# A change to a kernel

A Trainium2 kernel in raw Bass. Each change is traced through the code before it is run; then its result is given, and at the end why.

## The inputs

From the reference program:

~~~python
D_MODEL = 1024
BATCH = 1
SEQ = 512
DEPTH = 2
GRID_W = 64
CTX_LEN = 256
N_MIXERS = 2
N_RET = (DEPTH + 1) // 2
N_MLA = DEPTH // 2
EPS = 1e-6
ROPE_BASE = 10000.0
RET_HEADS = 4
RET_DK = D_MODEL // RET_HEADS
RET_DV = 2 * RET_DK
RET_VW = RET_HEADS * RET_DV
RET_CHUNK = 128
RET_IN = 2 * D_MODEL + 3 * RET_VW
MLA_HEADS = 8
MLA_NOPE = 128
MLA_ROPE = 64
MLA_QK = MLA_NOPE + MLA_ROPE
MLA_V = 128
MLA_Q_RANK = 384
MLA_KV_RANK = 256
MLA_IN = MLA_Q_RANK + MLA_KV_RANK + MLA_ROPE
ATTN_BLOCK = 128
N_EXPERTS = 64
TOP_K = 8
N_GROUPS = 8
TOPK_GROUPS = 4
EXPERT_FF = 256
SHARED_FF = 256
ROUTED_SCALE = 2.5
kernel_name = 'hybrid_retention_mla_moe_dit'
~~~

The reference program's inputs, by name, type and shape:

~~~text
x: float32 [1, 512, 1024]
c: float32 [1, 1024]
ctx: float32 [1, 256, 1024]
c_ctx: float32 [1024]
ada_w: float32 [2, 1024, 6144]
ada_b: float32 [2, 6144]
norm_mix: float32 [2, 1024]
norm_ffn: float32 [2, 1024]
ret_w_in: float32 [1, 1024, 8192]
ret_decay_f: float32 [1, 4]
ret_decay_b: float32 [1, 4]
ret_w_o: float32 [1, 2048, 1024]
mla_w_in: float32 [1, 1024, 704]
mla_q_a_norm: float32 [1, 384]
mla_w_q_b: float32 [1, 384, 1536]
mla_kv_a_norm: float32 [1, 256]
mla_w_kv_b: float32 [1, 256, 2048]
mla_q_norm: float32 [1, 192]
mla_k_norm: float32 [1, 192]
mla_w_o: float32 [1, 1024, 1024]
router_w: float32 [2, 1024, 64]
router_bias: float32 [2, 64]
exp_w_gu: float32 [2, 64, 1024, 512]
exp_w_down: float32 [2, 64, 256, 1024]
sh_w_gu: float32 [2, 1024, 512]
sh_w_down: float32 [2, 256, 1024]
~~~

## The kernel

This version passes the check below. Parts that the changes do not touch are left out, as marked.

~~~python
from contextlib import ExitStack
import numpy as np
import concourse.bass as bass
from concourse import mybir
ALU = mybir.AluOpType
ACT = mybir.ActivationFunctionType
AX_X = mybir.AxisListType.X
F32 = mybir.dt.float32
F32R = mybir.dt.float32r
BF16 = mybir.dt.bfloat16
U32 = mybir.dt.uint32
I32 = mybir.dt.int32
P = 128
D = 1024
KD = D // P
SEQ, CTX = 512, 256
TC, TL = CTX // P, SEQ // P
T = TC + TL
GRID_W = 64
EPS = 1e-6
H, DK, DV = 4, 256, 512
VW = H * DV
MH, NOPE, ROPE, MV = 8, 128, 64, 128
# ... lines 24 to 27 left out
FF = 256
ROUTED_SCALE = 2.5
NC = 512
# ... lines 31 to 34 left out
class Kit:
# ... lines 36 to 39 left out
    def sem(self, name):
        self.n += 1
        self.sems.append(self.nc.alloc_semaphore(f"{name}_{self.n}"))
        return self.sems[-1]
# ... lines 44 to 47 left out
    def sb(self, ctx, name, shape, dt=F32):
        self.n += 1
        return ctx.enter_context(self.nc.sbuf_tensor(f"{name}_{self.n}", shape, dt))
# ... lines 51 to 56 stand in the diff
    W = 6 * D
    RING = 4
    groups = W // NC // RING
    with ExitStack() as ctx:
        cond = k.sb(ctx, "cond", [P, 2, KD])
        silu = k.sb(ctx, "silu", [P, KD, 2])
        ring = k.sb(ctx, "ring", [P, RING, KD, NC])
        bias = k.sb(ctx, "bias", [2, depth * W])
        rows = k.sb(ctx, "rows", [2, depth * W])
        acc = k.ps(ctx, "acc", [P, RING, NC])
        cond_in, bias_in, silu_ready = k.sem("cond_in"), k.sem("bias_in"), k.sem("silu_ready")
        w_in = [k.sem(f"ada_w_in{j}") for j in range(RING)]
        slot_free, bank_free = k.sem("slot_free"), k.sem("bank_free")
        product, rows_ready, rows_out = k.sem("product"), k.sem("rows_ready"), k.sem("rows_out")
        block = ctx.enter_context(nc.Block())
# ... lines 72 to 87 left out
        def _(act):
            act.wait_ge(cond_in, 32)
            act.activation(silu[:].rearrange("p k s -> p s k"), cond[:], ACT.Silu).then_inc(silu_ready, 1)
        @block.tensor
        def _(pe):
            pe.wait_ge(silu_ready, 1)
            with pe.Fori(0, depth * groups) as g:
                for j in range(RING):
                    pe.wait_ge(w_in[j], 16 * (g + 1))
                    pe.wait_ge(bank_free, RING * g + j + 1)
                    for kk in range(KD):
                        mm = pe.matmul(acc[0:2, j, :], silu[:, kk, :], ring[:, j, kk, :],
                                       start=(kk == 0), stop=(kk == KD - 1))
                        if kk == KD - 1:
                            mm.then_inc(product, 1)
        @block.vector
        def _(dve):
            dve.sem_inc(bank_free, RING)
            dve.wait_ge(bias_in, 16)
            with dve.Fori(0, depth * groups) as g:
                for j in range(RING):
                    dve.wait_ge(product, RING * g + j + 1)
                    at = bass.ds((g * RING + j) * NC, NC)
                    dve.tensor_tensor(rows[:, at], acc[0:2, j, :], bias[:, at], ALU.add).then_inc(rows_ready, 1)
# ... lines 112 to 118 stand in the diff
    streams = sorted({int(t >= TC) for t in tiles})
    with ExitStack() as ctx:
        gain = k.sb(ctx, "gain", [P, D])
        scale = k.sb(ctx, "scale", [P, 2, D])
# ... lines 123 to 128 left out
        h = k.sb(ctx, "h", [P, 2, D])
        turned = k.ps(ctx, "turned", [P, 2, D])
# ... lines 131 to 137 stand in the diff
        def _(sp):
            if x_dram is not None:
                sp.dma_start(x_sb[:, 0:TC], x_dram[0].rearrange("b (t p) d -> p (b t) d", p=P)).then_inc(x_in, 16)
                sp.dma_start(x_sb[:, TC:T], x_dram[1].rearrange("b (t p) d -> p (b t) d", p=P)).then_inc(x_in, 16)
            sp.dma_start(gain[:], norm_w.partition_broadcast(P)).then_inc(rows_in, 16)
# ... lines 143 to 153 left out
        def _(act):
            if x_dram is not None:
                act.wait_ge(x_in, 32)
            for i, t in enumerate(tiles):
                if i:
                    act.wait_ge(squares, i)
                act.activation(square[:], x_sb[:, t], ACT.Square, accum_out=ms[:, t:t + 1]).then_inc(squares, 1)
            act.wait_ge(ms_ready, 1)
            act.activation(root[:, t0:T], mse[:, t0:T], ACT.Sqrt).then_inc(root_ready, 1)
            for i, t in enumerate(tiles):
                act.wait_ge(h_turned, i + 1)
                act.activation(hT[:, :, i * P:(i + 1) * P], turned[:, i % 2].rearrange("p (k m) -> p k m", k=KD),
# ... lines 166 to 171 stand in the diff
            dve.wait_ge(squares, n)
            dve.tensor_scalar(mse[:, t0:T], ms[:, t0:T], 1.0 / D, EPS, ALU.mult, ALU.add).then_inc(ms_ready, 1)
# ... lines 174 to 176 left out
            dve.wait_ge(scale_ready, len(streams))
            for i, t in enumerate(tiles):
                s = int(t >= TC)
                if i >= 2:
                    dve.wait_ge(h_turned, i - 1)
                    if h_dram is not None:
                        dve.wait_ge(h_out[i % 2], 16 * (i // 2))
# ... lines 184 to 195 stand in the diff
def reached(s, i):
# ... lines 197 to 207 stand in the diff
        tri = k.sb(ctx, "tri", [P, 2, P])
        dec = k.sb(ctx, "dec", [P, 2, H])
# ... lines 210 to 217 stand in the diff
        gate = x_sb[:].rearrange("p t (s n) -> p s t n", s=2)
# ... lines 219 to 227 left out
        qk_ps = [bank[:, 0], bank[:, 1]]
        vg_ps = [bank[:, 2], bank[:, 3]]
        turn_ps = [bank[:, 4], bank[:, 5]]
# ... lines 231 to 237 stand in the diff
        lg_step, tri_done, table_ready = k.sem("lg_step"), k.sem("tri_done"), k.sem("table_ready")
        scored, probs_ready = k.sem("scored"), k.sem("probs_ready")
# ... lines 240 to 248 stand in the diff
                sp.dma_start(cos[:], c["ret_cos"].rearrange("p (t a b n) -> p t a b n", t=TL, a=2, b=2)).then_inc(const_in, 16)
                sp.dma_start(sin[:], c["ret_sin"].rearrange("p (t a b n) -> p t a b n", t=TL, a=2, b=2)).then_inc(const_in, 16)
                sp.dma_start(rel[:], c["ret_rel"].rearrange("p (s n) -> p s n", s=2)).then_inc(const_in, 16)
                sp.dma_start(tri[:], c["ret_tri"].rearrange("p (s n) -> p s n", s=2)).then_inc(const_in, 16)
# ... lines 253 to 283 stand in the diff
                    pe.wait_ge(probs_ready, T * h + i - 1 + 1)
                js = range(TC) if i < TC else range(T)
# ... lines 286 to 299 left out
            def turn_o(h, i):
                pe.wait_ge(o_ready, T * h + i + 1 + 1)
                if i >= 2:
                    pe.wait_ge(oT_ready, T * h + i - 1 + 1)
                for j in range(4):
                    mm = pe.transpose(turn_ps[i % 2][:, j * P:(j + 1) * P], o[:, i % 2, j * P:(j + 1) * P], ident[:])
# ... lines 306 to 332 stand in the diff
                        scores(h, i + 1)
# ... lines 334 to 337 left out
        @block.scalar
# ... lines 339 to 371 stand in the diff
                        act.wait_ge(y_done, n + 1)
                        act.wait_ge(squares, n + 1)
                        act.activation(square[:], y_ps[s], ACT.Square, accum_out=ss[:, s:s + 1]).then_inc(squares, 1)
# ... lines 375 to 419 stand in the diff
                    if i >= 2:
# ... lines 421 to 438 left out
                for i in range(T):
# ... lines 440 to 454 left out
                    else:
# ... lines 456 to 512 stand in the diff
# ... lines 513 to 515 left out
    GU = 3
    streams = sorted({int(t >= TC) for t in tiles})
    with ExitStack() as ctx:
        w_gu = k.sb(ctx, "sh_gu", [P, KD, 2 * FF])
        w_down = k.sb(ctx, "sh_down", [P, K2, D])
        gate = k.sb(ctx, "gate", [P, 2, D])
# ... lines 522 to 524 left out
        gated = k.sb(ctx, "gated", [P, 2, D])
# ... lines 526 to 528 left out
        before = k.sb(ctx, "before", [P, P], BF16)
# ... lines 530 to 565 left out
        gu_ps = [bank[:, 2 + g] for g in range(GU)]
        turn_ps = bank[:, 5, 0:FF]
        y_ps = bank[:, 6:8].rearrange("p b n -> p (b n)")
        gu_in, down_in, gate_in = k.sem("gu_in"), k.sem("down_in"), k.sem("gate_in")
        gu_done, silu_ready, prod_ready, prod_turned, prodT_ready, y_done, gated_ready, x_ready = (
            k.sem(x) for x in ("gu_done", "silu_ready", "prod_ready", "prod_turned", "prodT_ready", "y_done", "gated_ready", "x_ready"))
# ... lines 572 to 575 left out
        block = ctx.enter_context(nc.Block())
        @block.sync
        def _(sp):
            sp.dma_start(rw[:], a["router_w"][layer].rearrange("(k p) e -> p k e", p=P)).then_inc(const_in, 16)
            sp.dma_start(bias[:], a["router_bias"][layer].partition_broadcast(P)).then_inc(const_in, 16)
            sp.dma_start(lower[:], c["lower"].rearrange("p (g f) -> p g f", g=NG)).then_inc(const_in, 16)
            sp.wait_ge(made, 1)
            sp.dma_start(book.table_dram.rearrange("(p b) o -> p (b o)", p=P), nowhere[:]).then_inc(table_zeroed, 16)
            sp.dma_start(w_gu[:], a["sh_w_gu"][layer].rearrange("(k p) n -> p k n", p=P)).then_inc(gu_in, 16)
            sp.dma_start(w_down[:], a["sh_w_down"][layer].rearrange("(k p) n -> p k n", p=P)).then_inc(down_in, 16)
            for s in streams:
                sp.dma_start(gate[:, s], mod_dram[s, layer][5 * D:6 * D].partition_broadcast(P)).then_inc(gate_in, 16)
            sp.wait_ge(expert_ready, 1)
            sp.dma_start(book.expert_dram, expert_i[:]).then_inc(expert_out, 16)
            sp.wait_ge(expert_out, 16)
# ... lines 591 to 753 left out
def experts(k, ident, layer, book, h_dram, y_dram):
    nc, a = k.nc, k.a
    K2 = FF // P
    HK = KD // 2
    with ExitStack() as ctx:
        raw_gu = k.sb(ctx, "raw_gu", [P, 2, HK, 2 * FF])
        raw_down = k.sb(ctx, "raw_down", [P, K2, D])
        gu_hi = k.sb(ctx, "gu_hi", [P, 2, KD, 2 * FF], F32R)
        gu_lo = k.sb(ctx, "gu_lo", [P, 2, KD, 2 * FF], F32R)
        down_hi = k.sb(ctx, "down_hi", [P, 2, K2, D], F32R)
        down_lo = k.sb(ctx, "down_lo", [P, 2, K2, D], F32R)
# ... lines 765 to 770 left out
        xT_hi = k.sb(ctx, "xT_hi", [P, 2, D], F32R)
        xT_lo = k.sb(ctx, "xT_lo", [P, 2, D], F32R)
        act_g = k.sb(ctx, "act_g", [P, FF])
        prod = k.sb(ctx, "prod", [P, FF])
        prodT_hi = k.sb(ctx, "prodT_hi", [P, FF], F32R)
        prodT_lo = k.sb(ctx, "prodT_lo", [P, FF], F32R)
        y = k.sb(ctx, "y", [P, 2, D])
        bank = k.ps(ctx, "bank", [P, 8, NC])
        turn_ps = bank[:, 0:2].rearrange("p b n -> p (b n)")
        gu_ps = [bank[:, 2], bank[:, 3]]
        small_ps = bank[:, 4, 0:FF]
        y_ps = bank[:, 6:8].rearrange("p b n -> p (b n)")
# ... lines 783 to 792 left out
        turned, xT_hi_ready, xT_ready, gu_done, silu_ready, prod_ready = (
            k.sem(x) for x in ("turned", "xT_hi_ready", "xT_ready", "gu_done", "silu_ready", "prod_ready"))
        prod_turned, prodT_hi_ready, prodT_ready, y_done, y_ready = (
            k.sem(x) for x in ("prod_turned", "prodT_hi_ready", "prodT_ready", "y_done", "y_ready"))
        block = ctx.enter_context(nc.Block())
# ... lines 798 to 827 left out
        def _(pool):
# ... lines 829 to 868 left out
            pool.sem_inc(passed, 1)
# ... lines 870 to 879 stand in the diff
                    pe.wait_ge(xT_ready, 2 * i + j)
                for kk in range(KD):
                    mm = pe.transpose(turn_ps[:, kk * P:(kk + 1) * P], rows[:, j, kk * P:(kk + 1) * P], ident[:])
                mm.then_inc(turned, 1)
            def gate_up(i, j):
# ... lines 885 to 887 left out
                for kk in range(KD):
# ... lines 889 to 895 stand in the diff
                for kk in range(K2):
                    mm = pe.transpose(small_ps[:, kk * P:(kk + 1) * P], prod[:, kk * P:(kk + 1) * P], ident[:])
                mm.then_inc(prod_turned, 1)
            def down(i, j):
# ... lines 900 to 903 left out
                for half in range(2):
# ... lines 905 to 911 stand in the diff
            for way in range(2):
                mm = pe.transpose(small_ps[:, way * book.blocks:(way + 1) * book.blocks], table_f[:, way],
                                  ident[0:book.blocks, 0:book.blocks])
# ... lines 915 to 1023 left out
def combine(k, layer, x_sb, tiles, book, y_dram, mod_dram):
# ... lines 1025 to 1027 left out
    RING = 4
    streams = sorted({int(t >= TC) for t in tiles})
    with ExitStack() as ctx:
        gate = k.sb(ctx, "gate", [P, 2, D])
        picked = k.sb(ctx, "picked", [P, RING, HALF, D])
        acc = k.sb(ctx, "acc", [P, D])
        gate_in, added = k.sem("gate_in"), k.sem("added")
        picked_in = [k.sem(f"picked_in{r}") for r in range(RING)]
        block = ctx.enter_context(nc.Block())
# ... lines 1037 to 1039 left out
        def _(sp):
            for s in streams:
                sp.dma_start(gate[:, s], mod_dram[s, layer][5 * D:6 * D].partition_broadcast(P)).then_inc(gate_in, 16)
            for t in range(n):
                for s in range(2):
                    m = 2 * t + s
                    if m >= RING:
                        sp.wait_ge(added, STEPS * ((m - RING) // 2) + HALF * (s + 1))
                    sp.dma_start(picked[:, m % RING], y_rows[t, s]).then_inc(picked_in[m % RING], 16)
# ... lines 1049 to 1073 left out
        self.slot = k.sb(ctx, "slot", [P, n, TOPK], U32)
# ... lines 1075 to 1083 left out
        h_dram = nc.dram_tensor(f"h_{layer}", [n * P, D], F32).ap()
        with ExitStack() as normed:
            hT = k.sb(normed, "hT", [P, KD, n * P])
# ... lines 1087 to 1099 left out
        w = k.sb(ctx, "w_in", [P, KD, MLA_IN])
# ... lines 1101 to 1103 left out
        cos = k.sb(ctx, "cos", [P, TL, 2, 2, ROPE // 4])
        sin = k.sb(ctx, "sin", [P, TL, 2, 2, ROPE // 4])
# ... lines 1106 to 1113 left out
        turn_ps = [bank[:, 4:6].rearrange("p b n -> p (b n)"), bank[:, 6:8].rearrange("p b n -> p (b n)")]
        w_in, rows_in = k.sem("w_in"), k.sem("rows_in")
        product, copied, squared = k.sem("product"), k.sem("copied"), k.sem("squared")
# ... lines 1117 to 1124 left out
        block = ctx.enter_context(nc.Block())
        @block.sync
        def _(sp):
            for half in range(2):
                ks = slice(half * KD // 2, (half + 1) * KD // 2)
                sp.dma_start(w[:, ks], a["mla_w_in"][0].rearrange("(k p) n -> p k n", p=P)[:, ks]).then_inc(w_in, 16)
            sp.dma_start(gq[:], a["mla_q_a_norm"][0].partition_broadcast(P)).then_inc(rows_in, 16)
            sp.dma_start(gkv[:], a["mla_kv_a_norm"][0].partition_broadcast(P)).then_inc(rows_in, 16)
            sp.dma_start(gkr[:], a["mla_k_norm"][0, NOPE:QK].partition_broadcast(P)).then_inc(rows_in, 16)
            sp.dma_start(cos[:], c["mla_cos"].rearrange("p (t a b n) -> p t a b n", t=TL, a=2, b=2)).then_inc(rows_in, 16)
            sp.dma_start(sin[:], c["mla_sin"].rearrange("p (t a b n) -> p t a b n", t=TL, a=2, b=2)).then_inc(rows_in, 16)
# ... lines 1136 to 1205 left out
def latent_up(k, qaT, kvaT, q_sb, kv_sb, rq, rk):
    nc, a = k.nc, k.a
    KQ, KK = QR // P, KVR // P
# ... lines 1209 to 1216 left out
        product, copied, squared, reduced = k.sem("product"), k.sem("copied"), k.sem("squared"), k.sem("reduced")
        mean_ready, root_ready, step = k.sem("mean_ready"), k.sem("root_ready"), k.sem("step")
        items = [("q", t) for t in range(TL)] + [("kv", t) for t in range(T)]
        block = ctx.enter_context(nc.Block())
        @block.sync
        def _(sp):
            sp.dma_start(wq[:], a["mla_w_q_b"][0].rearrange("(k p) n -> p k n", p=P)).then_inc(wq_in, 16)
            sp.dma_start(wkv[:], a["mla_w_kv_b"][0].rearrange("(k p) n -> p k n", p=P)).then_inc(wkv_in, 16)
# ... lines 1225 to 1287 left out
        cos = k.sb(ctx, "cos", [P, TL, 2, 2, ROPE // 4])
        sin = k.sb(ctx, "sin", [P, TL, 2, 2, ROPE // 4])
# ... lines 1290 to 1309 left out
        top_step, inv_step, attended, oT_ready = k.sem("top_step"), k.sem("inv_step"), k.sem("attended"), k.sem("oT_ready")
        block = ctx.enter_context(nc.Block())
# ... lines 1312 to 1317 left out
        def _(sp):
            sp.dma_start(gqn[:], a["mla_q_norm"][0, 0:NOPE].partition_broadcast(P)).then_inc(rows_in, 16)
            sp.dma_start(gqr[:], a["mla_q_norm"][0, NOPE:QK].partition_broadcast(P)).then_inc(rows_in, 16)
            sp.dma_start(gkn[:], a["mla_k_norm"][0, 0:NOPE].partition_broadcast(P)).then_inc(rows_in, 16)
            sp.dma_start(cos[:], c["mla_cos"].rearrange("p (t a b n) -> p t a b n", t=TL, a=2, b=2)).then_inc(rows_in, 16)
            sp.dma_start(sin[:], c["mla_sin"].rearrange("p (t a b n) -> p t a b n", t=TL, a=2, b=2)).then_inc(rows_in, 16)
# ... lines 1324 to 1338 left out
                    def head(x, lo, hi):
                        return x[:, :, bass.ds(h, 1), lo:hi].rearrange("p t o n -> p t (o n)")
# ... lines 1341 to 1513 left out
def latent_attention(k, ident, x_sb, mod_dram):
    with ExitStack() as ctx:
        oT = k.sb(ctx, "oT", [P, MH, SEQ])
        with ExitStack() as heads:
# ... lines 1518 to 1521 left out
            with ExitStack() as low:
                qaT = k.sb(low, "qaT", [P, QR // P, SEQ])
                kvaT = k.sb(low, "kvaT", [P, KVR // P, T * P])
                with ExitStack() as h:
                    hT = k.sb(h, "hT", [P, KD, T * P])
                    norm_modulate(k, ident, 1, 0, k.a["norm_mix"][1], mod_dram, list(range(T)), x_sb=x_sb, hT=hT)
# ... lines 1528 to 1534 stand in the diff
# ... lines 1535 to 1540 left out
    def rope(rot_dim):
        ang = np.stack(angles(rot_dim), 1).astype(np.float32)
        cos = np.repeat(np.cos(ang)[:, :, None, :], 2, axis=2)
        sin = np.sin(ang)[:, :, None, :] * np.array([-1, 1], np.float32)[None, None, :, None]
# ... lines 1545 to 1557 left out
def build(nc, a, consts, out, dbg=None):
    k = Kit(nc, a, consts)
    mod_dram = nc.dram_tensor("mod", [2, 2, 6 * D], F32).ap()
    y_dram = nc.dram_tensor("y", [T * TOPK * P, D], F32).ap()
    with ExitStack() as ctx:
        ident = k.sb(ctx, "ident", [P, P])
        ident_in = k.sem("ident_in")
        with nc.Block() as block:
            @block.sync
            def _(sp):
                sp.dma_start(ident[:], consts["ident"]).then_inc(ident_in, 16)
# ... lines 1569 to 1581 stand in the diff
        expert_layer(k, ident, 1, x_sb, list(range(TC, T)), mod_dram, y_dram)
        x_out = k.sem("x_out")
        with nc.Block() as block:
            @block.sync
            def _(sp):
                sp.dma_start(out[0].rearrange("(t p) d -> p t d", p=P), x_sb[:, TC:T]).then_inc(x_out, 16)
                sp.wait_ge(x_out, 16)
# ... lines 1589 to 1609 left out
~~~

## The check

Each version is built for the chip and then run in the instruction-level simulator with its race detector on. The run must end, and the outputs must be finite and agree with the reference within bounds. A version can fail by a data race, a semaphore race, a deadlock, NaN or inf, wrong values, a read of memory that it has not written, or a refusal by the build. The simulator fills memory that was never written with NaN and refuses most reads of bytes that still belong to an earlier tile.

## Change 1, to the kernel above

~~~diff
--- before.py
+++ after.py
@@ -51,6 +51,10 @@
     def ps(self, ctx, name, shape, dt=F32):
         self.n += 1
         return ctx.enter_context(self.nc.psum_tensor(f"{name}_{self.n}", shape, dt))
+def three_passes(pe, out, hi, lo, w_hi, w_lo, first, final):
+    pe.matmul(out, hi, w_hi, start=first, stop=False)
+    pe.matmul(out, hi, w_lo, start=False, stop=False)
+    return pe.matmul(out, lo, w_hi, start=False, stop=final)
 def conditioning(k, mod_dram):
     nc, a = k.nc, k.a
     depth = a["ada_w"].shape[0]
@@ -112,7 +116,7 @@
                     dve.wait_ge(rows_ready, RING * g + j + 1)
                     dve.sem_inc(bank_free, 1)
                     dve.sem_inc(slot_free, 1)
-def norm_modulate(k, ident, layer, which, norm_w, mod_dram, tiles, x_sb, hT, x_dram=None, h_dram=None):
+def norm_modulate(k, ident, layer, which, norm_w, mod_dram, tiles, x_sb, hT, hT_lo=None, x_dram=None, h_dram=None):
     nc, a = k.nc, k.a
     n = len(tiles)
     t0 = tiles[0]
@@ -131,7 +135,7 @@
         x_in, rows_in = k.sem("x_in"), k.sem("rows_in")
         squares, ms_ready, root_ready, rinv_ready = k.sem("squares"), k.sem("ms_ready"), k.sem("root_ready"), k.sem("rinv_ready")
         scale_ready, scaled, h_ready = k.sem("scale_ready"), k.sem("scaled"), k.sem("h_ready")
-        h_turned, hT_ready = k.sem("h_turned"), k.sem("hT_ready")
+        h_turned, hT_ready, lo_ready = k.sem("h_turned"), k.sem("hT_ready"), k.sem("lo_ready")
         h_out = [k.sem("h_out0"), k.sem("h_out1")]
         block = ctx.enter_context(nc.Block())
         @block.sync
@@ -166,6 +170,11 @@
                                ACT.Copy).then_inc(hT_ready, 1)
         @block.vector
         def _(dve):
+            def split(i):
+                dve.wait_ge(hT_ready, i + 1)
+                at = slice(i * P, (i + 1) * P)
+                dve.tensor_tensor(hT_lo[:, :, at], turned[:, i % 2].rearrange("p (k m) -> p k m", k=KD), hT[:, :, at].bitcast(F32),
+                                  ALU.subtract).then_inc(lo_ready, 1)
             dve.wait_ge(rows_in, 16 * (1 + 2 * len(streams)))
             for s in streams:
                 dve.scalar_tensor_tensor(scale[:, s], scale[:, s], 1.0, gain[:], ALU.add, ALU.mult).then_inc(scale_ready, 1)
@@ -184,12 +193,16 @@
                 dve.scalar_tensor_tensor(h[:, i % 2], x_sb[:, t], rinv[:, t:t + 1], scale[:, s], ALU.mult, ALU.mult).then_inc(scaled, 1)
                 dve.wait_ge(scaled, i + 1)
                 dve.tensor_tensor(h[:, i % 2], h[:, i % 2], shift[:, s], ALU.add).then_inc(h_ready, 1)
+                if hT_lo is not None and i:
+                    split(i - 1)
+            if hT_lo is not None:
+                split(n - 1)
         @block.tensor
         def _(pe):
             for i in range(n):
                 pe.wait_ge(h_ready, i + 1)
                 if i >= 2:
-                    pe.wait_ge(hT_ready, i - 1)
+                    pe.wait_ge(hT_ready if hT_lo is None else lo_ready, i - 1)
                 for kk in range(KD):
                     mm = pe.transpose(turned[:, i % 2, kk * P:(kk + 1) * P], h[:, i % 2, kk * P:(kk + 1) * P], ident[:])
                 mm.then_inc(h_turned, 1)
@@ -197,11 +210,14 @@
     if s == 0:
         return list(range(i + 1))
     return list(range(i, TC)) if i < TC else list(range(TC)) + list(range(i, T))
-def retention(k, ident, hT, oT, x_sb):
+def retention(k, ident, hT, hT_lo, oT_dram, x_sb):
     nc, a, c = k.nc, k.a, k.c
     w_in = a["ret_w_in"][0].rearrange("(k p) n -> p k n", p=P)
     with ExitStack() as ctx:
-        ring = k.sb(ctx, "w", [P, 2, KD, NC])
+        raw = k.sb(ctx, "w", [P, 2, KD, DK])
+        w_hi = k.sb(ctx, "w_hi", [P, 2, KD, DK], F32R)
+        w_lo = k.sb(ctx, "w_lo", [P, 2, KD, DK], F32R)
+        oT = k.sb(ctx, "oT", [P, 4, T * P])
         cos = k.sb(ctx, "cos", [P, TL, 2, 2, 64])
         sin = k.sb(ctx, "sin", [P, TL, 2, 2, 64])
         rel = k.sb(ctx, "rel", [P, 2, T * P])
@@ -210,8 +226,8 @@
         lgp = k.sb(ctx, "lgp", [P, 2, H])
         lg = k.sb(ctx, "lg", [P, 2, H])
         decay = k.sb(ctx, "decay", [P, 2, T * P])
-        qk = k.sb(ctx, "qk", [P, 2, NC])
-        rot = k.sb(ctx, "rot", [P, 2, 2, 2, 64])
+        qk = k.sb(ctx, "qk", [P, 2, DK])
+        rot = k.sb(ctx, "rot", [P, 2, 2, 64])
         qT = k.sb(ctx, "qT", [P, 2, T * P])
         kT = k.sb(ctx, "kT", [P, 2, T * P])
         v = k.sb(ctx, "v", [P, T, DV])
@@ -231,7 +247,8 @@
         score_ps = [bank[:, 0:2].rearrange("p b n -> p (b n)"), bank[:, 2:4].rearrange("p b n -> p (b n)")]
         y_ps = [bank[:, 6], bank[:, 7]]
         const_in, dec_in = k.sem("const_in"), k.sem("dec_in")
-        w_qk, w_v, w_gf, w_gb = (k.sem(x) for x in ("w_qk", "w_v", "w_gf", "w_gb"))
+        w_in_raw = [k.sem("w_in0"), k.sem("w_in1")]
+        w_hi_ready, w_ready, oT_out = k.sem("w_hi_ready"), k.sem("w_ready"), k.sem("oT_out")
         weighed = k.sem("weighed")
         qk_done, qk_read, vg_done, vg_read = k.sem("qk_done"), k.sem("qk_read"), k.sem("vg_done"), k.sem("vg_read")
         rope_step, qk_ready, qk_turned, qkT_ready = k.sem("rope_step"), k.sem("qk_ready"), k.sem("qk_turned"), k.sem("qkT_ready")
@@ -240,9 +257,11 @@
         y_done, squares, ms_ready, root_ready, rinv_ready = (k.sem(x) for x in ("y_done", "squares", "ms_ready", "root_ready", "rinv_ready"))
         read_ready, o_ready, o_turned, oT_ready = k.sem("read_ready"), k.sem("o_ready"), k.sem("o_turned"), k.sem("oT_ready")
         block = ctx.enter_context(nc.Block())
-        VG = 3 * T
-        wv = w_in[:, :, 2 * D:].rearrange("p k (s h n) -> p s h k n", s=3, h=H)
-        wqk = w_in[:, :, 0:2 * D].rearrange("p k (s h n) -> p s h k n", s=2, h=H)
+        PIECES = 8
+        QU = 2 * T
+        VG = 6 * T
+        w_qk = w_in[:, :, 0:2 * D].rearrange("p k (s h n) -> p s h k n", s=2, h=H)
+        w_vg = w_in[:, :, 2 * D:].rearrange("p k (s h f n) -> p s f h k n", s=3, h=H, f=2)
         @block.sync
         def _(sp):
             with nc.allow_non_contiguous_dma(reason="small constants"):
@@ -253,31 +272,29 @@
                 sp.dma_start(dec[:, 0], a["ret_decay_f"][0].partition_broadcast(P)).then_inc(dec_in, 16)
                 sp.dma_start(dec[:, 1], a["ret_decay_b"][0].partition_broadcast(P)).then_inc(dec_in, 16)
                 with sp.Fori(0, H) as h:
-                    sp.wait_ge(vg_done, VG * h + 1)
-                    for s in range(2):
-                        sp.dma_start(ring[:, 0, :, s * DK:(s + 1) * DK], wqk[:, s, h]).then_inc(w_qk, 16)
-                    sp.dma_start(ring[:, 1], wv[:, 0, h]).then_inc(w_v, 16)
-                    sp.wait_ge(qk_done, T * (h + 1))
-                    sp.dma_start(ring[:, 0], wv[:, 1, h]).then_inc(w_gf, 16)
-                    sp.wait_ge(vg_done, VG * h + T + 1)
-                    sp.dma_start(ring[:, 1], wv[:, 2, h]).then_inc(w_gb, 16)
+                    for piece in range(PIECES):
+                        sp.wait_ge(w_ready, PIECES * h + piece + 1)
+                        w = w_qk[:, piece, h] if piece < 2 else w_vg[:, piece // 2 - 1, piece % 2, h]
+                        sp.dma_start(raw[:, piece % 2], w).then_inc(w_in_raw[piece % 2], 16)
+            sp.wait_ge(oT_out, 16 * (H + 1))
         @block.tensor
         def _(pe):
             for opened in (vg_done, qk_turned, o_turned):
                 pe.sem_inc(opened, 1)
             def project(out, slot, t):
                 for kk in range(KD):
-                    mm = pe.matmul(out, hT[:, kk, t * P:(t + 1) * P], ring[:, slot, kk, :],
-                                   start=(kk == 0), stop=(kk == KD - 1))
+                    at = slice(t * P, (t + 1) * P)
+                    mm = three_passes(pe, out, hT[:, kk, at], hT_lo[:, kk, at], w_hi[:, slot, kk], w_lo[:, slot, kk],
+                                      kk == 0, kk == KD - 1)
                 return mm
-            def turn_qk(h, t):
-                pe.wait_ge(qk_ready, T * h + t + 1)
-                if t >= 2:
-                    pe.wait_ge(qkT_ready, 2 * (T * h + t - 1))
+            def turn_qk(h, u):
+                pe.wait_ge(qk_ready, QU * h + u + 1)
+                if u >= 2:
+                    pe.wait_ge(qkT_ready, QU * h + u - 1)
                 else:
                     pe.wait_ge(oT_ready, T * h + 1)
-                for j in range(4):
-                    mm = pe.transpose(turn_ps[t % 2][:, j * P:(j + 1) * P], qk[:, t % 2, j * P:(j + 1) * P], ident[:])
+                for j in range(2):
+                    mm = pe.transpose(turn_ps[u % 2][:, j * P:(j + 1) * P], qk[:, u % 2, j * P:(j + 1) * P], ident[:])
                 mm.then_inc(qk_turned, 1)
             def scores(h, i):
                 if i >= 2:
@@ -306,27 +323,26 @@
                 mm.then_inc(o_turned, 1)
             with pe.Fori(0, H) as h:
                 pe.wait_ge(probs_ready, T * h + 1)
-                for ci, (w_sem, w_count) in enumerate(((w_qk, 2), (w_v, 1), (w_gf, 1), (w_gb, 1))):
-                    pe.wait_ge(w_sem, 16 * w_count * (h + 1))
+                for piece in range(PIECES):
+                    pe.wait_ge(w_ready, PIECES * h + piece + 1 + 2)
                     for t in range(T):
-                        if ci == 0:
-                            if t >= 2:
-                                pe.wait_ge(qk_read, T * h + t - 1)
-                            mm = project(qk_ps[t % 2], 0, t)
-                            mm.then_inc(qk_done, 1)
-                            if t >= 1:
-                                turn_qk(h, t - 1)
+                        if piece < 2:
+                            u = piece * T + t
+                            if u >= 2:
+                                pe.wait_ge(qk_read, QU * h + u - 1)
+                            project(qk_ps[u % 2][:, 0:DK], piece % 2, t).then_inc(qk_done, 1)
+                            if u >= 1:
+                                turn_qk(h, u - 1)
                         else:
-                            m = (ci - 1) * T + t
+                            m = (piece - 2) * T + t
                             if m >= 2:
                                 pe.wait_ge(vg_read, VG * h + m - 1)
-                            mm = project(vg_ps[m % 2], ci % 2, t)
-                            mm.then_inc(vg_done, 1)
+                            project(vg_ps[m % 2][:, 0:DK], piece % 2, t).then_inc(vg_done, 1)
                             if m == 0:
-                                turn_qk(h, T - 1)
-                pe.wait_ge(qkT_ready, 2 * T * (h + 1))
+                                turn_qk(h, QU - 1)
+                pe.wait_ge(qkT_ready, QU * (h + 1))
                 pe.wait_ge(vg_read, VG * (h + 1))
-                pe.wait_ge(qk_read, T * (h + 1))
+                pe.wait_ge(qk_read, QU * (h + 1))
                 scores(h, 0)
                 for i in range(T):
                     if i + 1 < T:
@@ -339,33 +355,44 @@
         def _(act):
             for opened in (squares, oT_ready):
                 act.sem_inc(opened, 1)
+            act.sem_inc(oT_out, 16)
             act.wait_ge(dec_in, 32)
             act.activation(lgp[:], dec[:], ACT.Exp).then_inc(lg_step, 1)
             act.wait_ge(const_in, 64)
             act.wait_ge(lg_step, 2)
-            with act.Fori(0, H) as h:
+            def split(n, slot):
+                act.wait_ge(w_in_raw[slot], 8 * (n + 2 - slot))
+                act.activation(w_hi[:, slot], raw[:, slot], ACT.Copy).then_inc(w_hi_ready, 1)
+            def head(h, more):
                 act.wait_ge(probs_ready, T * h + 1)
                 for s in range(2):
                     act.activation(decay[:, s], rel[:, s], ACT.Exp, scale=lg[:, s, bass.ds(h, 1)]).then_inc(table_ready, 1)
-                for t in range(T):
-                    act.wait_ge(qk_turned, T * h + t + 1 + 1)
-                    at = slice(t * P, (t + 1) * P)
-                    turned = turn_ps[t % 2].rearrange("p (s d n) -> p s d n", s=2, d=2)
-                    act.activation(qT[:, :, at], turned[:, 0], ACT.Copy).then_inc(qkT_ready, 1)
-                    act.activation(kT[:, :, at], turned[:, 1], ACT.Copy, scale=DK ** -0.5).then_inc(qkT_ready, 1)
-                for m in range(VG):
-                    t = m % T
-                    act.wait_ge(vg_done, VG * h + m + 1 + 1)
-                    if m < T:
-                        if m == 0:
-                            act.wait_ge(o_ready, T * h + 1)
-                        act.activation(v[:, t], vg_ps[m % 2], ACT.Copy).then_inc(vg_read, 1)
-                    else:
-                        act.activation(gate[:, m // T - 1, t], vg_ps[m % 2], ACT.Silu).then_inc(vg_read, 1)
-                def copy_oT(h, i):
+                for piece in range(PIECES):
+                    for t in range(T):
+                        if piece < 2:
+                            u = piece * T + t
+                            act.wait_ge(qk_turned, QU * h + u + 1 + 1)
+                            dst, scale = (qT, 1.0) if piece == 0 else (kT, DK ** -0.5)
+                            act.activation(dst[:, :, t * P:(t + 1) * P], turn_ps[u % 2][:, 0:DK].rearrange("p (d n) -> p d n", d=2),
+                                           ACT.Copy, scale=scale).then_inc(qkT_ready, 1)
+                            continue
+                        m = (piece - 2) * T + t
+                        act.wait_ge(vg_done, VG * h + m + 1 + 1)
+                        half = slice(piece % 2 * DK, (piece % 2 + 1) * DK)
+                        if piece < 4:
+                            if m == 0:
+                                act.wait_ge(o_ready, T * h + 1)
+                            act.activation(v[:, t, half], vg_ps[m % 2][:, 0:DK], ACT.Copy).then_inc(vg_read, 1)
+                        else:
+                            act.activation(gate[:, piece // 2 - 2, t, half], vg_ps[m % 2][:, 0:DK], ACT.Silu).then_inc(vg_read, 1)
+                    if piece + 2 < PIECES or more:
+                        split(PIECES * h + piece + 2, piece % 2)
+                def copy_oT(i):
                     act.wait_ge(o_turned, T * h + i + 1 + 1)
-                    act.activation(oT[:, bass.ds(h * 4, 4), i * P:(i + 1) * P],
-                                   turn_ps[i % 2].rearrange("p (d n) -> p d n", d=4), ACT.Copy).then_inc(oT_ready, 1)
+                    if i == 0:
+                        act.wait_ge(oT_out, 16 * (h + 1))
+                    act.activation(oT[:, :, i * P:(i + 1) * P], turn_ps[i % 2].rearrange("p (d n) -> p d n", d=4),
+                                   ACT.Copy).then_inc(oT_ready, 1)
                 for i in range(T):
                     for s in range(2):
                         n = 2 * (T * h + i) + s
@@ -375,45 +402,59 @@
                         act.wait_ge(ms_ready, n + 1)
                         act.activation(root[:, s:s + 1], mse[:, s:s + 1], ACT.Sqrt).then_inc(root_ready, 1)
                     if i >= 1:
-                        copy_oT(h, i - 1)
-                copy_oT(h, T - 1)
+                        copy_oT(i - 1)
+                copy_oT(T - 1)
+                act.wait_ge(oT_ready, T * (h + 1) + 1)
+                act.dma_start(oT_dram[bass.ds(h, 1)].rearrange("o p d n -> p (o d) n"), oT[:]).then_inc(oT_out, 16)
+            split(0, 0)
+            split(1, 1)
+            with act.Fori(0, H - 1) as h:
+                head(h, more=True)
+            head(H - 1, more=False)
         @block.vector
         def _(dve):
+            def split(slot, n):
+                dve.wait_ge(w_hi_ready, n + 1)
+                dve.tensor_tensor(w_lo[:, slot], raw[:, slot], w_hi[:, slot].bitcast(F32), ALU.subtract).then_inc(w_ready, 1)
             for opened in (probs_ready, read_ready, o_ready):
                 dve.sem_inc(opened, 1)
+            dve.sem_inc(w_ready, 2)
             dve.wait_ge(const_in, 64)
             dve.wait_ge(lg_step, 1)
             dve.tensor_scalar(lg[:], lgp[:], -1.0, None, ALU.mult).then_inc(lg_step, 1)
-            with dve.Fori(0, H) as h:
+            def head(h, more):
                 for s in range(2):
                     dve.wait_ge(table_ready, 2 * h + s + 1)
                     at = slice((T - 1) * P, T * P) if s == 0 else slice(0, P)
                     dve.tensor_tensor(decay[:, s, at], decay[:, s, at], tri[:, s], ALU.mult).then_inc(tri_done, 1)
-                for t in range(T):
-                    n = T * h + t
-                    dve.wait_ge(qk_done, n + 1)
-                    if t >= 2:
-                        dve.wait_ge(qk_turned, n - 1 + 1)
-                    else:
-                        dve.wait_ge(qk_turned, T * h + 1)
-                    if t < TC:
-                        dve.tensor_copy(qk[:, t % 2], qk_ps[t % 2]).then_inc(qk_ready, 1)
+                for piece in range(PIECES):
+                    for t in range(T if piece < 2 else 0):
+                        u = piece * T + t
+                        n = QU * h + u
+                        dve.wait_ge(qk_done, n + 1)
+                        if u >= 2:
+                            dve.wait_ge(qk_turned, n - 1 + 1)
+                        else:
+                            dve.wait_ge(qk_turned, QU * h + 1)
+                        if t < TC:
+                            dve.tensor_copy(qk[:, u % 2], qk_ps[u % 2][:, 0:DK]).then_inc(qk_ready, 1)
+                            dve.wait_ge(qk_ready, n + 1)
+                            dve.sem_inc(qk_read, 1)
+                            continue
+                        m = 2 * TL * h + TL * piece + t - TC
+                        src = qk_ps[u % 2][:, 0:DK].rearrange("p (a b n) -> p a b n", a=2, b=2)
+                        dst = qk[:, u % 2].rearrange("p (a b n) -> p a b n", a=2, b=2)
+                        lt = t - TC
+                        dve.tensor_tensor(dst, src, cos[:, lt], ALU.mult).then_inc(rope_step, 1)
+                        for b in range(2):
+                            dve.tensor_tensor(rot[:, :, b], src[:, :, 1 - b], sin[:, lt, :, b], ALU.mult).then_inc(rope_step, 1)
+                        dve.wait_ge(rope_step, 3 * (m + 1))
+                        dve.sem_inc(qk_read, 1)
+                        dve.tensor_tensor(qk[:, u % 2], qk[:, u % 2], rot[:].rearrange("p a b n -> p (a b n)"),
+                                          ALU.add).then_inc(qk_ready, 1)
                         dve.wait_ge(qk_ready, n + 1)
-                        dve.sem_inc(qk_read, 1)
-                        continue
-                    m = TL * h + t - TC
-                    src = qk_ps[t % 2].rearrange("p (s a b n) -> p s a b n", s=2, a=2, b=2)
-                    dst = qk[:, t % 2].rearrange("p (s a b n) -> p s a b n", s=2, a=2, b=2)
-                    lt = t - TC
-                    for s in range(2):
-                        dve.tensor_tensor(dst[:, s], src[:, s], cos[:, lt], ALU.mult).then_inc(rope_step, 1)
-                        for b in range(2):
-                            dve.tensor_tensor(rot[:, s, :, b], src[:, s, :, 1 - b], sin[:, lt, :, b], ALU.mult).then_inc(rope_step, 1)
-                    dve.wait_ge(rope_step, 6 * (m + 1))
-                    dve.sem_inc(qk_read, 1)
-                    dve.tensor_tensor(qk[:, t % 2], qk[:, t % 2], rot[:].rearrange("p s a b n -> p (s a b n)"),
-                                      ALU.add).then_inc(qk_ready, 1)
-                    dve.wait_ge(qk_ready, n + 1)
+                    if piece + 2 < PIECES or more:
+                        split(piece % 2, PIECES * h + piece + 2)
                 def weigh(h, i):
                     n = T * h + i
                     dve.wait_ge(scored, n + 1)
@@ -456,57 +497,113 @@
                         dve.wait_ge(o_turned, T * h + 1)
                     dve.tensor_tensor(o[:, i % 2], read[:, 0], read[:, 1], ALU.add).then_inc(o_ready, 1)
                     dve.wait_ge(o_ready, n + 1 + 1)
-def project_out(k, oT, kt, w, gate_row, mod_dram, x_sb, tiles, x_dram=None):
+            split(0, 0)
+            split(1, 1)
+            with dve.Fori(0, H - 1) as h:
+                head(h, more=True)
+            head(H - 1, more=False)
+def project_out(k, kt, w, gate_row, mod_dram, x_sb, tiles, oT=None, oT_dram=None, x_dram=None):
     nc = k.nc
     n = len(tiles)
+    KP = 4
+    pieces = kt // KP
     streams = sorted({int(t >= TC) for t in tiles})
     with ExitStack() as ctx:
-        w_sb = k.sb(ctx, "wo", [P, 2, kt, NC])
+        raw_w = k.sb(ctx, "raw_wo", [P, KP, NC])
+        raw_o = k.sb(ctx, "raw_oT", [P, KP, n * P]) if oT is None else None
+        w_hi, w_lo = k.sb(ctx, "wo_hi", [P, 2, KP, NC], F32R), k.sb(ctx, "wo_lo", [P, 2, KP, NC], F32R)
+        o_hi, o_lo = k.sb(ctx, "oT_hi", [P, kt, n * P], F32R), k.sb(ctx, "oT_lo", [P, kt, n * P], F32R)
         gate = k.sb(ctx, "gate", [P, 2, D])
         gated = k.sb(ctx, "gated", [P, 2, NC])
-        acc = k.ps(ctx, "acc", [P, 4, NC])
-        w_in = [k.sem("wo_in0"), k.sem("wo_in1")]
+        acc = k.ps(ctx, "acc", [P, 8, NC])
+        w_in, o_in = k.sem("wo_in"), k.sem("oT_in")
+        w_hi_ready, w_ready, o_hi_ready, o_split = (k.sem(x) for x in ("w_hi_ready", "w_ready", "o_hi_ready", "o_split"))
         x_in, gate_in = k.sem("x_in"), k.sem("gate_in")
-        product, gated_ready, x_ready = k.sem("product"), k.sem("gated_ready"), k.sem("x_ready")
+        product, w_used, gated_ready, x_ready = k.sem("product"), k.sem("w_used"), k.sem("gated_ready"), k.sem("x_ready")
         block = ctx.enter_context(nc.Block())
+        def o_piece(q):
+            return raw_o[:] if oT is None else oT[:, q * KP:(q + 1) * KP]
         @block.sync
         def _(sp):
             for j in range(2):
-                for part in range(2):
-                    half = slice(part * kt // 2, (part + 1) * kt // 2)
-                    sp.dma_start(w_sb[:, j, half], w.rearrange("(k p) n -> p k n", p=P)[:, half, j * NC:(j + 1) * NC]).then_inc(w_in[j], 16)
-            for s in streams:
-                sp.dma_start(gate[:, s], mod_dram[s, gate_row[0]][gate_row[1] * D:(gate_row[1] + 1) * D].partition_broadcast(P)).then_inc(gate_in, 16)
-            if x_dram is not None:
-                sp.dma_start(x_sb[:, 0:TC], x_dram[0].rearrange("b (t p) d -> p (b t) d", p=P)).then_inc(x_in, 16)
-                sp.dma_start(x_sb[:, TC:T], x_dram[1].rearrange("b (t p) d -> p (b t) d", p=P)).then_inc(x_in, 16)
+                for q in range(pieces):
+                    m = j * pieces + q
+                    if m == pieces - 1:
+                        for s in streams:
+                            sp.dma_start(gate[:, s], mod_dram[s, gate_row[0]][gate_row[1] * D:(gate_row[1] + 1) * D].partition_broadcast(P)).then_inc(gate_in, 16)
+                        if x_dram is not None:
+                            sp.dma_start(x_sb[:, 0:TC], x_dram[0].rearrange("b (t p) d -> p (b t) d", p=P)).then_inc(x_in, 16)
+                            sp.dma_start(x_sb[:, TC:T], x_dram[1].rearrange("b (t p) d -> p (b t) d", p=P)).then_inc(x_in, 16)
+                    if m:
+                        sp.wait_ge(w_ready, m)
+                    sp.dma_start(raw_w[:], w.rearrange("(k p) n -> p k n", p=P)[:, q * KP:(q + 1) * KP, j * NC:(j + 1) * NC]).then_inc(w_in, 16)
+                    if j == 0 and oT is None:
+                        if q:
+                            sp.wait_ge(o_split, q)
+                        sp.dma_start(raw_o[:], oT_dram[q]).then_inc(o_in, 16)
         @block.tensor
         def _(pe):
             for j in range(2):
-                pe.wait_ge(w_in[j], 32)
-                for i in range(n):
-                    m = j * n + i
-                    if m >= 4:
-                        pe.wait_ge(gated_ready, m - 3)
-                    for kk in range(kt):
-                        mm = pe.matmul(acc[:, m % 4], oT[:, kk, i * P:(i + 1) * P], w_sb[:, j, kk, :],
-                                       start=(kk == 0), stop=(kk == kt - 1))
-                    mm.then_inc(product, 1)
+                for q in range(pieces):
+                    slot = (j * pieces + q) % 2
+                    pe.wait_ge(w_ready, j * pieces + q + 1)
+                    if j == 0:
+                        pe.wait_ge(o_split, q + 1)
+                    for i in range(n):
+                        m = j * n + i
+                        if q == 0 and m >= 8:
+                            pe.wait_ge(gated_ready, m - 7)
+                        at = slice(i * P, (i + 1) * P)
+                        for kk in range(q * KP, (q + 1) * KP):
+                            mm = three_passes(pe, acc[:, m % 8], o_hi[:, kk, at], o_lo[:, kk, at], w_hi[:, slot, kk % KP], w_lo[:, slot, kk % KP],
+                                              kk == 0, kk == kt - 1)
+                        if q == pieces - 1:
+                            mm.then_inc(product, 1)
+                    if q < pieces - 1:
+                        mm.then_inc(w_used, 1)
+        @block.scalar
+        def _(act):
+            for m in range(2 * pieces):
+                act.wait_ge(w_in, 16 * (m + 1))
+                if m >= 2:
+                    j, q = divmod(m - 2, pieces)
+                    if q == pieces - 1:
+                        act.wait_ge(product, (j + 1) * n)
+                    else:
+                        act.wait_ge(w_used, j * (pieces - 1) + q + 1)
+                act.activation(w_hi[:, m % 2], raw_w[:], ACT.Copy).then_inc(w_hi_ready, 1)
+                if m < pieces:
+                    if oT is None:
+                        act.wait_ge(o_in, 16 * (m + 1))
+                    act.activation(o_hi[:, m * KP:(m + 1) * KP], o_piece(m), ACT.Copy).then_inc(o_hi_ready, 1)
         @block.vector
         def _(dve):
-            dve.wait_ge(gate_in, 16 * len(streams))
-            if x_dram is not None:
-                dve.wait_ge(x_in, 32)
-            for j in range(2):
+            def split(m):
+                dve.wait_ge(w_hi_ready, m + 1)
+                dve.tensor_tensor(w_lo[:, m % 2], raw_w[:], w_hi[:, m % 2].bitcast(F32), ALU.subtract).then_inc(w_ready, 1)
+                if m < pieces:
+                    dve.wait_ge(o_hi_ready, m + 1)
+                    at = slice(m * KP, (m + 1) * KP)
+                    dve.tensor_tensor(o_lo[:, at], o_piece(m), o_hi[:, at].bitcast(F32), ALU.subtract).then_inc(o_split, 1)
+            def add(j):
                 at = slice(j * NC, (j + 1) * NC)
                 for i, t in enumerate(tiles):
                     m = j * n + i
                     dve.wait_ge(product, m + 1)
                     if m >= 2:
                         dve.wait_ge(x_ready, m - 1)
-                    dve.tensor_tensor(gated[:, m % 2], acc[:, m % 4], gate[:, int(t >= TC), at], ALU.mult).then_inc(gated_ready, 1)
+                    dve.tensor_tensor(gated[:, m % 2], acc[:, m % 8], gate[:, int(t >= TC), at], ALU.mult).then_inc(gated_ready, 1)
                     dve.wait_ge(gated_ready, m + 1)
                     dve.tensor_tensor(x_sb[:, t, at], x_sb[:, t, at], gated[:, m % 2], ALU.add).then_inc(x_ready, 1)
+            for m in range(pieces + 1):
+                split(m)
+            dve.wait_ge(gate_in, 16 * len(streams))
+            if x_dram is not None:
+                dve.wait_ge(x_in, 32)
+            add(0)
+            for m in range(pieces + 1, 2 * pieces):
+                split(m)
+            add(1)
 def route(k, ident, layer, hT, x_sb, tiles, book, mod_dram):
     nc, a, c = k.nc, k.a, k.c
     n = len(tiles)
@@ -870,10 +967,6 @@
         @block.tensor
         def _(pe):
             last = last_pair(pe)
-            def three(dst, hi, lo, w_hi, w_lo, first, final):
-                pe.matmul(dst, hi, w_hi, start=first, stop=False)
-                pe.matmul(dst, hi, w_lo, start=False, stop=False)
-                return pe.matmul(dst, lo, w_hi, start=False, stop=final)
             def turn_rows(i, j, first=False):
                 pe.wait_ge(rows_in[j], 16 * (i + 1))
                 if not first:
@@ -889,7 +982,7 @@
                     if kk == HK:
                         pe.wait_ge(gu_ready[1], b + 1)
                     x_at = slice(kk * P, (kk + 1) * P)
-                    mm = three(gu_ps[j], xT_hi[:, j, x_at], xT_lo[:, j, x_at], gu_hi[:, j, kk], gu_lo[:, j, kk], kk == 0, kk == KD - 1)
+                    mm = three_passes(pe, gu_ps[j], xT_hi[:, j, x_at], xT_lo[:, j, x_at], gu_hi[:, j, kk], gu_lo[:, j, kk], kk == 0, kk == KD - 1)
                 mm.then_inc(gu_done, 1)
             def turn_prod(i, j):
                 pe.wait_ge(prod_ready, 2 * i + j + 1)
@@ -905,7 +998,7 @@
                     at = slice(half * NC, (half + 1) * NC)
                     for kk in range(K2):
                         x_at = slice(kk * P, (kk + 1) * P)
-                        mm = three(y_ps[:, at], prodT_hi[:, x_at], prodT_lo[:, x_at], down_hi[:, j, kk, at], down_lo[:, j, kk, at],
+                        mm = three_passes(pe, y_ps[:, at], prodT_hi[:, x_at], prodT_lo[:, x_at], down_hi[:, j, kk, at], down_lo[:, j, kk, at],
                                    kk == 0, kk == K2 - 1)
                 mm.then_inc(y_done, 1)
             pe.wait_ge(table_f_ready, 1)
@@ -1528,7 +1621,7 @@
                     latent_down(k, ident, hT, qaT, kvaT, krT)
                 latent_up(k, qaT, kvaT, q_sb, kv_sb, rq, rk)
             attention(k, ident, q_sb, kv_sb, rq, rk, krT, oT)
-        project_out(k, oT, MH, k.a["mla_w_o"][0], (1, 2), mod_dram, x_sb, list(range(TC, T)))
+        project_out(k, MH, k.a["mla_w_o"][0], (1, 2), mod_dram, x_sb, list(range(TC, T)), oT=oT)
 def shape_constants():
     out = {"ident": np.eye(P, dtype=np.float32)}
     def angles(rot_dim):
@@ -1569,13 +1662,12 @@
                 sp.wait_ge(ident_in, 16)
         conditioning(k, mod_dram)
         x_sb = k.sb(ctx, "x", [P, T, D])
-        with ExitStack() as first:
-            oT = k.sb(first, "oT", [P, VW // P, T * P])
-            with ExitStack() as mixer:
-                hT = k.sb(mixer, "hT", [P, KD, T * P])
-                norm_modulate(k, ident, 0, 0, a["norm_mix"][0], mod_dram, list(range(T)), x_sb, hT, x_dram=(a["ctx"], a["x"]))
-                retention(k, ident, hT, oT, x_sb)
-            project_out(k, oT, VW // P, a["ret_w_o"][0], (0, 2), mod_dram, x_sb, list(range(T)), x_dram=(a["ctx"], a["x"]))
+        oT_dram = nc.dram_tensor("oT", [H, P, 4, T * P], F32).ap()
+        with ExitStack() as mixer:
+            hT, hT_lo = k.sb(mixer, "hT_hi", [P, KD, T * P], F32R), k.sb(mixer, "hT_lo", [P, KD, T * P], F32R)
+            norm_modulate(k, ident, 0, 0, a["norm_mix"][0], mod_dram, list(range(T)), x_sb, hT, hT_lo, x_dram=(a["ctx"], a["x"]))
+            retention(k, ident, hT, hT_lo, oT_dram, x_sb)
+        project_out(k, VW // P, a["ret_w_o"][0], (0, 2), mod_dram, x_sb, list(range(T)), oT_dram=oT_dram, x_dram=(a["ctx"], a["x"]))
         expert_layer(k, ident, 0, x_sb, list(range(T)), mod_dram, y_dram)
         k.recycle_semaphores()
         latent_attention(k, ident, x_sb, mod_dram)
~~~

### Trace

1. Hunks in order.
- `three_passes` becomes module-level: three matmuls into one `out`.
- `norm_modulate` gains `hT_lo`, `lo_ready`, a DVE `split`, and a different PE wait for reuse of `turned`.
- `retention`: `ring` becomes `raw`, `w_hi`, `w_lo` (two slots, 256 columns). `oT` holds one head and is sent to `oT_dram`. `qk` and `rot` are halved. The new semaphores are `w_in_raw`, `w_hi_ready`, `w_ready` and `oT_out`.
- sync, PE, ACT and DVE loops run over 8 pieces; ACT and DVE peel the last head.
- `project_out`: weights come in pieces of 4 k-tiles, operands are split hi/lo, and 8 PSUM banks are used.
- `experts` calls the shared helper. `latent_attention` passes `oT=`; `build` makes `oT_dram`.

2. `norm_modulate`: can PE overwrite `turned` before the new DVE read? `split(i)` waits `hT_ready` i+1, and PE at i>=2 waits `lo_ready` i-1. At i=2 that is 1, so split(0) has finished with slot 0, and ACT before it. At i=5 the wait is 4, which is split(3). ACT and DVE read one slot in sequence. For a deadlock: in iteration i, DVE issues `h_ready` i+1 and then split(i-1), which needs transpose i-1, which needs split(i-3). That one is already past. After the loop, split(5) needs transpose 5, which needs `lo_ready` 4. No cycle is formed. The subtract has one PSUM input and one SBUF input, which is legal. The call in `build` gives `x_sb, hT, hT_lo` positionally, in the signature's order.

3. `raw` loading. DVE's `sem_inc(w_ready, 2)` opens it. sync waits 8h+piece+1: pieces 0 and 1 need 1 and 2, piece 2 needs 3 (split 0 done), and piece 0 of h=1 needs 9 (split 6 done, slot 0). ACT waits `8 * (n + 2 - slot)`: n=0 gives 16, n=1 slot 1 gives 16, n=2 gives 32, n=31 slot 1 gives 256, the 16th load of that slot. Load n+2 is issued only after split n, which had the full count for load n, so no two loads of one slot share the semaphore in flight. The arguments are `split(n, slot)` on ACT and `split(slot, n)` on DVE; each call uses its own order. Splits total 2 + 3*8 + 6 = 32, and loads total 32.

4. Could `w_hi`/`w_lo` be overwritten while PE reads them? ACT does split(8h+piece+2) after the piece. For piece 0 it has waited `qk_turned` for u=0..5. The transpose of u=5 follows project u=6 on PE and needs `qk_ready`, hence `qk_done` of u=5, so piece 0's matmuls are complete. For pieces 2 to 7 it waited `vg_done` for the piece's last tile. DVE writes `w_lo` after `w_hi_ready`, which inherits that order. PE waits 8h+piece+3, meaning split 8h+piece is finished.

5. Does that ordering deadlock at the piece edges? ACT's split(2) needs the transpose of u=5, which PE issues after project u=6 of piece 1. That needs `w_ready` 4, given by the two prologue splits plus the opening 2. DVE has done u=5 before blocking on split 2, so `qk_ready` 6 holds and `qk_read` 5 holds for u=6. Piece 1's last transpose u=11 follows project m=0 of piece 2, needing `w_ready` 5, which is split 2, done by ACT after piece 0. ACT then copies u=11 and does split 3, which unblocks piece 3. Across heads, splits 8 and 9 come in pieces 6 and 7, before the weighing, so PE finds them at h=1.

6. Banks and reuse in the 12-unit q/k phase. PE at u=2 waits `qk_read` 12h+1; DVE raises it after `rope_step` or after the copy's own wait. DVE's `qk` slot u waits `qk_turned` n, with one opened, so u-2 is turned. `turn_qk` waits `qkT_ready` 12h+u-1, now one increment per copy, so copy u-2 is done. `rope_step` grows by 3 per tile, m = 8h+4*piece+lt: the first wait is 3, the last in head 0 is 24, the first in head 1 is 27. `rot` is reused only after `qk_ready` n+1. For scores PE waits `qkT_ready` 12(h+1), `vg_read` 36(h+1) and `qk_read` 12(h+1), so banks 0 to 3 are free.

7. Values. `w_qk[:, piece, h]` gives q then k; piece 1 is copied to `kT` with `DK ** -0.5`. `w_vg` index `piece // 2 - 1` gives 0,0,1,1,2,2 with f = `piece % 2`, matching `half`, and `gate` index `piece // 2 - 2` gives 0,0,1,1. The rotary views are [P,2,2,64], matching `cos[:, lt]`. `v` is guarded by `o_ready` 6h+1 at m=0, and the later gate writes follow it in ACT's stream.

8. `oT`. ACT waits `oT_ready` 6(h+1)+1, all six copies, then issues the DMA. The next head's first copy waits `oT_out` 16(h+1): 16 from the opening at h=0, 32 at h=1. sync ends on 80 = 16 + 4*16. The Trainium skill's DMA page says the full increment means that the data has landed; that covers both the DRAM reader and the reuse of `oT`. Head h lands in `oT_dram[h]`, read as k-tiles 4q..4q+3, the old `h * 4` index.

9. Space. In retention the replaced items were 24576+32768+49152+4096+2048 = 112640 bytes and are now 49152+49152+12288+2048+1024 = 113664, a growth of 1 KiB. The printed buffers with `x` and `ident` come to about 185,000 of about 213,000 bytes; the others are left out. `project_out` on layer 0 is 25088+8192+12288+32768+98304+8192+4096 = 188928, which fits. `acc` is 8 banks, exactly PSUM's size, with the earlier PSUM contexts closed.

10. `project_out`, n=6, pieces=4. sync's load m waits `w_ready` m, so `raw_w` is free. `raw_o` waits `o_split` q. ACT at m=2,3,4 waits `w_used` 1,2,3, at m=5 `product` 6, at m=6,7 `w_used` 4,5; each is the piece last held by that slot. PE keeps six groups open in banks 0 to 5, one per bank, so `start` clears no other group's bits. That is the hazard the Trainium skill's PSUM page warns of. At j=1, m=8..11 reuse banks 0 to 3 after `gated_ready` 1..4.

11. Deadlock there? DVE does splits 0..4 before `add(0)`. Split 4 needs `w_used` 3, from PE's third piece. `add(0)` needs `product`, from piece 3, with `w_ready` 4 already given. The gate and x loads are issued at m=3, before sync's next wait. PE's m=8 wait is met by `add(0)`; then split 5 has `product` 6. Layer 1: pieces=2, splits 0..2, then add, split 3 (`product` 4), add. Banks 0 to 7 are never reused. `raw_o` is None and no line touches it, since `o_piece` takes `oT`.

12. Operand types: `hT`, `hT_lo`, `w_hi`, `w_lo`, `o_hi`, `o_lo` are all F32R, written by ACT or DVE into that type; `raw` tiles are never matmul operands. `experts` keeps the same three calls under the new name. The dropped lo*lo term is tiny. `expert_layer`'s call of `norm_modulate` is left out, so its argument style cannot be checked; the printed latent call uses keywords.

13. Weighing: no fault was found. The riskiest access is the rewrite of `w_hi[:, slot]` while PE still streams that slot. It is closed by ACT's `act.wait_ge(qk_turned, QU * h + u + 1 + 1)`, and `vg_done` for later pieces, ahead of `split(PIECES * h + piece + 2, piece % 2)`. The forecast is a pass, with unseen space and the unseen call as the remaining risk.

Verdict before the run: it passes the check (chance of passing: 85 in 100).

### Result

The version passed the check.

## Why change 1 passed

A near version deadlocked:

~~~text
DeadlockException: Deadlock detected!
simulate(): machine quiescent with 40 timeline(s) still parked — deadlock:
  core 0 I-3422: parked on SemWait { wait: SyncWait { sync_type: semaphore, id: 160, ant_name: Some("w_ready_116"), wait_mode: sem_ge_imm, wait_value: Some(6), wait_reg: None }, receive_overhead_ns: 0 }
  core 0 I-3753: parked on SemWait { wait: SyncWait { sync_type: semaphore, id: 167, ant_name: Some("gated_ready_123"), wait_mode: sem_ge_imm, wait_value: Some(1), wait_reg: None }, receive_overhead_ns: 29 }
~~~

From that version to this one:

~~~diff
--- before.py
+++ after.py
@@ -529,4 +529,10 @@
                 for q in range(pieces):
                     m = j * pieces + q
+                    if m == pieces - 1:
+                        for s in streams:
+                            sp.dma_start(gate[:, s], mod_dram[s, gate_row[0]][gate_row[1] * D:(gate_row[1] + 1) * D].partition_broadcast(P)).then_inc(gate_in, 16)
+                        if x_dram is not None:
+                            sp.dma_start(x_sb[:, 0:TC], x_dram[0].rearrange("b (t p) d -> p (b t) d", p=P)).then_inc(x_in, 16)
+                            sp.dma_start(x_sb[:, TC:T], x_dram[1].rearrange("b (t p) d -> p (b t) d", p=P)).then_inc(x_in, 16)
                     if m:
                         sp.wait_ge(w_ready, m)
@@ -536,9 +542,4 @@
                             sp.wait_ge(o_split, q)
                         sp.dma_start(raw_o[:], oT_dram[q]).then_inc(o_in, 16)
-            for s in streams:
-                sp.dma_start(gate[:, s], mod_dram[s, gate_row[0]][gate_row[1] * D:(gate_row[1] + 1) * D].partition_broadcast(P)).then_inc(gate_in, 16)
-            if x_dram is not None:
-                sp.dma_start(x_sb[:, 0:TC], x_dram[0].rearrange("b (t p) d -> p (b t) d", p=P)).then_inc(x_in, 16)
-                sp.dma_start(x_sb[:, TC:T], x_dram[1].rearrange("b (t p) d -> p (b t) d", p=P)).then_inc(x_in, 16)
         @block.tensor
         def _(pe):
~~~

The place where this most easily breaks is `project_out` on layer 0, where `pieces` is 4 and `n` is 6. DVE does splits 0 to 4 and then stops at `dve.wait_ge(gate_in, 16 * len(streams))`. sync's load 6 needs `w_ready` 6, which is split 5, and DVE does that only after `add(0)`. So the gate and x loads must stand on sync's queue ahead of that wait. The line `if m == pieces - 1:` puts them before load 3's wait, which splits 0 to 2 satisfy.

The near version issues them after all eight weight loads. sync then waits for split 5, split 5 waits for `add(0)`, and `add(0)` waits for loads that sync has not issued. The message fits. I-3422, parked on `w_ready_116` at 6, is likely sync before load 6. I-3753, parked on `gated_ready_123` at 1, is likely PE at m = 8, whose wait is `m - 7`. The message does not print DVE's own wait on `gate_in`.

The deciding rule comes from the code: sync's stream is in order, so a DMA written behind a wait is not issued until that wait is met. By the same count, layer 1 with two pieces would not stick: its last load needs `w_ready` 3, which splits 0 to 2 give (not run alone).

On a chip. No chip run of this version is shown, and a pass in the simulator leaves that open.

The trace in hindsight. The forecast was right. Step 11 decided it: "The gate and x loads are issued at m=3, before sync's next wait" is the line that the near version lacks, and its account of split 4, `add(0)`, PE's m=8 and split 5 recounts correctly. Step 13 ranked the rewrite of `w_hi` as the riskiest access; the near run failed elsewhere, at the order step 11 had closed. The result settles the doubts about unseen space and about the left-out `norm_modulate` call in `expert_layer`, for this build and simulator. Step 12's "tiny" for the dropped lo*lo term was asserted, not computed; the outputs stayed within the check's bounds.

To carry over. When a loader's DMAs gain per-piece waits on a consumer, check that every load the consumer needs before its next release is issued ahead of the loader's wait for that release, counting with the largest number of pieces.
